# A change to a kernel

A Trainium2 kernel in raw Bass. Each change is traced through the code before it is run; then its result is given, and at the end why.

## The inputs

From the reference program:

~~~python
D_MODEL = 1024
BATCH = 1
SEQ = 512
DEPTH = 1
N_META = 16
D_MIX = D_MODEL
D_SC = D_MIX // 2
D_CF = D_MIX - D_SC
N_GROUPS_SC = 8
N_GROUPS_CF = 8
SC_WIDTH = 3
CF_WIDTH = 31
D_IN = 3 * D_SC + 2 * D_CF
PEER_HEADS = 8
PEER_N_KEYS = 128
PEER_N_EXPERTS = PEER_N_KEYS * PEER_N_KEYS
PEER_D_KEY = 256
PEER_D_HALF = PEER_D_KEY // 2
PEER_TOPK = 16
PEER_CHUNK = 256
EPS = 1e-6
FFN_HIDDEN = 2816
FFN_RESIDUAL_WEIGHT = 0.5
MLA_HEADS = 8
MLA_NOPE_DIM = 64
MLA_ROPE_DIM = 32
MLA_V_DIM = 64
Q_LORA_RANK = 192
KV_LORA_RANK = 128
ROPE_THETA = 10000.0
MAX_POS_OFFSET = 1024
FOX_HEADS = 8
FOX_HEAD_DIM = 64
FOX_WIDTH = FOX_HEADS * FOX_HEAD_DIM
FOX_BF_MIN = 1.0
FOX_BF_MAX = 6.0
MLA_WIDTH = MLA_HEADS * MLA_V_DIM
Q_BLOCK = 128
RMS_EPS = 1e-6
IN_SPLIT_SIZES = (Q_LORA_RANK, KV_LORA_RANK, MLA_ROPE_DIM,
                  FOX_WIDTH, FOX_WIDTH, FOX_WIDTH, FOX_HEADS,
                  D_MODEL, D_MODEL)
IN_WIDTH = sum(IN_SPLIT_SIZES)
_drawn_inputs = setup_inputs
def setup_inputs(seed=0):
    out = dict(first_inputs(seed))
    for name, value in second_inputs(seed + 1).items():
        if name != "x":
            out[name + "_2"] = value
    return out
def setup_inputs(seed=0):
    import zlib
    import numpy as np
    out = dict(_drawn_inputs(seed))
    spreads = {}
    factors = {'cf_ln_b': 2.936,
     'out_norm_g_sc': 3.05,
     'out_norm_g_cf': 2.974,
     'norm_ffn_g': 2.762,
     'ffn1_norm_2': 6.613,
     'mix_norm_2': 8.0,
     'mla_q_lat_norm_2': 8.0,
     'mla_kv_lat_norm_2': 8.0,
     'mla_q_nope_gain_2': 8.0,
     'mla_q_rope_gain_2': 8.0,
     'mla_k_nope_gain_2': 8.0,
     'mla_k_rope_gain_2': 8.0,
     'fox_q_gain_2': 8.0,
     'fox_k_gain_2': 8.0,
     'b_gate_2': 38.303,
     'ffn2_norm_2': 19.834}
    for name, (base, spread) in spreads.items():
        noise = np.random.default_rng([zlib.crc32(name.encode()), seed]).standard_normal(out[name].shape)
        drawn = base * np.exp(spread * noise) if base else spread * noise
        out[name] = __import__('jax').numpy.asarray(drawn.astype(out[name].dtype))
    for name, factor in factors.items():
        out[name] = (out[name] * factor).astype(out[name].dtype)
    return out
~~~

## The kernel

This version passes the check below. Parts that the changes do not touch are left out, as marked.

~~~python
from contextlib import ExitStack
import numpy as np
import concourse.bass as bass
from concourse import mybir
P = 128
F = mybir.dt.float32
U = mybir.dt.uint32
I32 = mybir.dt.int32
R = mybir.dt.float32r
BF = mybir.dt.bfloat16
ALU = mybir.AluOpType
ACT = mybir.ActivationFunctionType
# ... lines 13 to 36 left out
NCHUNK = lay(CHUNKS, [("cf", 4), ("sc", 4), ("bg", 2), ("wout", 4), ("wq", 8), ("keys", 1), ("f1", 22), ("d1", 12),
                      ("lat", 2), ("fqkv", 6), ("gate", 8), ("qb", 1), ("kvb", 1), ("br", 4), ("wo", 4),
                      ("f2", 22), ("d2", 12)])
CHUNKS["wr"] = (CHUNKS["wq"][0], 2)
def chain_order(p):
    def ffn(f, d):
        return [((f, i, p), 2048) for i in range(22)] + [((d, i, p), 1024 if i % 6 == 5 else 2048) for i in range(12)]
    return (ffn("f1", "d1") + [(("lat", i, p), 4 * 360) for i in range(2)]
            + [(("fqkv", i, p), 2048) for i in range(6)] + [(("gate", 0, p), 2048)]
            + [(("qb", 0, p), 1536), (("kvb", 0, p), 1024)] + [(("gate", i, p), 2048) for i in range(1, 8)] + [(("br", i, p), 2048) for i in range(4)]
            + [(("wo", i, p), 2048) for i in range(4)] + ffn("f2", "d2"))
# ... lines 48 to 51 left out
SPLIT_LATE = ("f1", "d1", "lat", "fqkv", "gate", "br", "wo", "f2", "d2")
# ... lines 53 to 60 left out
    W[_key] = Chunk(_i, _key, _n, len(SPLITS) if is_split(_key) else None)
    if is_split(_key):
        SPLITS.append(W[_key])
EARLY = sum(c.key[0] in SPLIT_NAMES for c in SPLITS)
NPAIR = 7
PAIRS = 512
HALF = 256
START_ROW = 264
PACE = ((64, 3.85), (25, 3.3), (28, 2.1), (36, 2.85), (22, 2.6), (64, 3.85), (PAIRS, 2.6))
def clock(row):
    at, left = 0.0, row - START_ROW
    if left < 0:
        return 2.6 * left
    for n, us in PACE:
        if left <= n:
# ... lines 76 to 82 stand in the diff
    ROUTES.append(list(range(_at, _at + _k)))
ROUTE_AT = [2 if _n < 8 else 0 for _n in range(32)]
UP_TO = [(sum(ON_PE[:i]), i - sum(ON_PE[:i])) for i in range(PAIRS + 1)]
class Use:
    def __init__(self, bank, before, nth, after, when):
        self.bank, self.before, self.nth, self.after, self.when = bank, before, nth, after, when
class Plan:
    def __init__(self):
        self.fills, self.outs, self.at, self.uses, self.clock = [0] * 8, [0] * 8, 0, {}, 0.0
    def add(self, stage, banks, us=0.0, told=True):
        n = sum(1 for k in self.uses if k[0] == stage)
        for j, b in enumerate(banks):
            self.fills[b] += told
            self.outs[b] += 1
            self.clock += us
            self.uses[stage, n + j] = Use(b, self.outs[b] - 1, self.fills[b], self.outs[b], self.clock)
# ... lines 99 to 109 left out
def plan_banks():
# ... lines 111 to 126 left out
    for t in range(3):
        p.add("mix", [6, 7] if t == 1 else [4, 5], told=False)
    p.clock = 0.0
    for x in "AB":
# ... lines 131 to 142 left out
        for stage, n, us in (("norm_m", 4, 1.5), ("lat", 2, 5.0), ("fq", 2, 7.0), ("ratem", x == "B", 0.0), ("fk", 2, 7.0),
                             ("cum", 1, 3.0), ("fv", 2, 7.0), ("tfq", 4, 1.0), ("tfk", 4, 2.0), ("tlat", 2, 1.0)):
            p.ring(stage + x, n, us)
        p.add("gate" + x, [4] if x == "A" else [5, 5], 6.0)
        p.add("look" + x, [0, 1] * 8, 3.3)
        p.add("look" + x, [0, 1] * 8, 6.2)
        p.add("turn" + x, [2, 3] * 16)
        p.add("prep" + x, [6, 7] * 8)
        for blk in range(4):
            p.add("o" + x, [4 + blk % 2], told=False)
            p.add("fin" + x, [4 + blk % 2], 2.0)
            if blk in (1, 2):
                p.add("gate" + x, [3 + blk])
        p.add("gate" + x, [6, 7, 6, 7, 6] if x == "A" else [6, 7, 6, 7])
        p.at = 0
# ... lines 158 to 163 stand in the diff
    for key, _ in ORDER:
        name, c, p = (*key, "")[:3]
        if name in ("cf", "sc"):
            ends[key] = (name, 4 * c + 3)
        elif name == "bg":
            ends[key] = (name, 2 * c + 1)
        elif name in ("wq", "wr"):
            ends[key] = ("q", 2 * CALL_KEYS.index(key) + 1)
        elif name in ("f1", "f2"):
            ends[key] = ("up" + name[1] + p, c)
        elif name in ("d1", "d2") and c % 6 == 5:
            ends[key] = ("down" + name[1] + p, 2 * (c // 6) + 1)
        elif name == "lat" and c == 1:
            ends[key] = ("lat" + p, 1)
        elif name == "fqkv" and c % 2 == 1:
# ... lines 179 to 185 left out
        elif name == "wo" and c % 2 == 1:
            ends[key] = ("wo" + p, 2 * (c // 2) + 1)
# ... lines 188 to 206 left out
def program(nc, x, meta, wts, uv, rows, cols, pos, ident, tri, mask, out):
    with ExitStack() as ctx:
        def sb(name, shape, dt=F):
            return ctx.enter_context(nc.sbuf_tensor(name, shape, dt))
        def sem(name):
            return ctx.enter_context(nc.semaphore(name))
        B = plan_banks().uses
        bank = [ctx.enter_context(nc.psum_tensor(f"bank{i}", [P, 512], F)) for i in range(8)]
        full = [sem(f"bank{i}_full") for i in range(8)]
        outs = [sem(f"bank{i}_out") for i in range(8)]
# ... lines 217 to 220 left out
        idt = sb("idt", [P, P])
# ... lines 222 to 234 left out
        def ar(name, off, n, dt=F):
            assert off + n <= NA
            return nc.alloc_sbuf_tensor_at(name, [P, n], dt, offset=base + 4 * off)[:]
# ... lines 238 to 264 left out
        pairs_in = [sem(f"pair_landed{i}") for i in range(NPAIR)]
        dotted, diagd, v_used = sem("dotted"), sem("diag_made"), sem("v_used")
# ... lines 267 to 303 left out
        MISC, CHAIN, PAIR = 2048, 3584, RAW - 2048 * NPAIR
# ... lines 305 to 311 left out
        diag = [ar(f"diag{i}", CHAIN + 11264 + 128 * i, 128) for i in range(8)]
# ... lines 313 to 328 left out
        tact, wgt, minus = small(8), small(8), small(1)
        pair = [ar(f"pair{i}", PAIR + 2048 * i, 2048) for i in range(NPAIR)]
        LAYER = CHAIN + 6144
        assert LAYER + 12544 <= PAIR - 2048 + 2 * 256
# ... lines 333 to 336 left out
        FT = ar("ft", LAYER, 2048).rearrange("p (k t) -> p k t", k=8)
        H = ar("hidden", LAYER + 2048, 5632).rearrange("p (f t) -> p f t", f=22)
        frow = [ar(f"frow{i}", LAYER + 7680 + 1024 * i, 1024) for i in range(2)]
        fsg = [ar(f"fsg{i}", LAYER + 9728 + 256 * i, 256) for i in range(4)]
        QFT = ar("qft", LAYER + 2048, 2048).rearrange("p (h t) -> p h t", h=8)
        QMT = ar("qmt", LAYER + 4096, 2048).rearrange("p (h t) -> p h t", h=8)
        TMP = ar("tmp", LAYER + 6144, 1024)
        QM = [ar(f"qm{i}", LAYER + 7168 + 768 * i, 768).rearrange("p (h n) -> p h n", h=8) for i in range(2)]
        FQ = ar("fq", LAYER + 7168, 2 * 8 * 66).rearrange("p (t h n) -> p t h n", t=2, h=8)
        FK = ar("fk", LAYER + 8704, 2 * 8 * 66).rearrange("p (t h n) -> p t h n", t=2, h=8)
        YM = [ar(f"ym{i}", LAYER + 8704 + 512 * i, 512) for i in range(2)]
        PTB = {"A": [ar(f"pta{i}", LAYER + 9728 + 256 * i, 256) for i in range(4)],
               "B": [ar(f"ptb{i}", LAYER + 12544 + 512 * i if i < 3 else MISC, 512) for i in range(4)]}
        assert LAYER + 12544 + 3 * 512 <= PAIR
        PB = {"A": [rowt[:, 256 * i:256 * i + 256] for i in range(4)],
              "B": [rowt[:, 512 * i:512 * i + 512] for i in range(4)]}
        YFT = ar("yft", LAYER + 10752, 1024).rearrange("p (k t) -> p k t", k=4)
        LAT = ar("lat", LAYER + 10752, 2 * 360).rearrange("p (t n) -> p t n", t=2)
        QLT = ar("qlt", LAYER + 11776, 512).rearrange("p (k t) -> p k t", k=2)
        KLT = ar("klt", LAYER + 12288, 256)
        YMT = ar("ymt", LAYER + 2048, 1024).rearrange("p (k t) -> p k t", k=4)
        SIGS = {x: [ar(f"sig{x}{i}", LAYER + a, 256 * n) for i, (a, n) in enumerate(places)]
                for x, places in (("A", ((12544, 2), (3072, 4), (6144, 10))), ("B", ((9728, 4), (3072, 2), (6144, 10))))}
        SIG = {x: [s[:, a:a + 256] for s in pieces for a in range(0, s.shape[1], 256)] for x, pieces in SIGS.items()}
        MT = ar("mt", LAYER, 2048).rearrange("p (k t) -> p k t", k=8)
        def parted(name, hi, lo, k):
            return [ar(f"{name}_{x}", a, k * HALF, R).rearrange("p (k t) -> p k t", k=k) for x, a in (("hi", hi), ("lo", lo))]
        FT2, H2 = parted("ft", LAYER, 0, 8), parted("hidden", LAYER + 2048, PAIR, 22)
        YFT2, YMT2 = parted("yft", LAYER + 10752, MISC + 512, 4), parted("ymt", LAYER + 2048, PAIR, 4)
        MT2 = parted("mt", LAYER, 0, 8)
        ntmp = [ar(f"ntmp{i}", PAIR + 512 * i, 512) for i in range(4)]
        assert MISC + 512 + 1024 <= CHAIN and PAIR + 6144 <= LOW
        FTS = {"1": [FT2[0], ar("ft_early", LAYER + 10752, 8 * HALF, R).rearrange("p (k t) -> p k t", k=8)], "m": FT2, "2": FT2}
        nearly = [ar(f"nearly{i}", LAYER + 9728 + 512 * i, 512) for i in range(2)]
        rate_on = [rowt[:, P * i:P * i + P] for i in range(2)]
        RATE = {"1": rowt[:, HALF:2 * HALF], "2": rowt[:, HALF:2 * HALF], "m": ar("rate_m", LAYER + 14080, HALF)}
        assert LAYER + 14080 + HALF <= PAIR
        LF, LA, LB, CC = (small(32).rearrange("p (t h) -> p t h", t=4) for _ in range(4))
        PF = small(4)
        ANG, KI, RR, COS, SIN, SG1 = (small(64).rearrange("p (t n) -> p t n", t=4) for _ in range(6))
        KR, KR2 = (small(128).rearrange("p (t n) -> p t n", t=4) for _ in range(2))
        qs, qi_, qr_ = small(12), small(12), small(12)
        sm8 = [small(8) for _ in range(12)]
        mx, ls, li = ([small(8) for _ in range(2)] for _ in range(3))
        sqb = [TMP[:, 0:512], TMP[:, 512:1024]]
        def half(s):
            return hbufs[s % 4 if s < 8 else s % 2]
        def half_was(s):
            return s - 4 if s < 10 else s - 2
        def halves_of(s, k, kt, sl, n=2048):
            w = half(s)[:, :, 0:n].rearrange("p s (k n) -> p s k n", k=k)
# ... lines 388 to 392 left out
        def through(e, key):
# ... lines 394 to 396 left out
            else:
                e.wait_ge(full[B[end].bank], B[end].nth)
        def filled(e, stage, n):
            b = B[stage, n]
            e.wait_ge(full[b.bank], b.nth)
            return bank[b.bank], outs[b.bank]
        def taken(e, stage, n):
            b = B[stage, n]
            e.wait_ge(outs[b.bank], b.after)
        def row_used(e, i):
            if ON_PE[i]:
# ... lines 408 to 415 left out
        def loads(e):
# ... lines 417 to 427 left out
            e.dma_start(idt[:], ident[0]).then_inc(const_in, 16)
# ... lines 429 to 452 left out
        def products(e):
            def mm(o, a, b, start, stop):
                return e.matmul(o, a, b, start=start, stop=stop)
            def mm3(o, a, b, start, stop):
                mm(o, a[0], b[0], start, False)
                mm(o, a[0], b[1], False, False)
                return mm(o, a[1], b[0], False, stop)
            def fresh(stage, n):
                b = B[stage, n]
                if b.before:
                    e.wait_ge(outs[b.bank], b.before)
                return bank[b.bank], full[b.bank]
            def turned_rows(k, stage, i, src, n=P):
                e.wait_ge(n_row, NORMS[k] + i + 1)
                for q in range(2):
                    o, done = fresh(stage, 2 * i + q)
                    for j in range(4):
                        kt = 4 * q + j
                        ins = e.transpose(o[:, j * P:j * P + n], src[0:n, kt * P:(kt + 1) * P], idt[0:n, 0:n])
# ... lines 472 to 527 left out
            def mean_squares(stage, n, tiles, t0, squared_):
                o, done = fresh(stage, n)
                for t in tiles:
                    e.wait_ge(sq_wide, squared_ + t + 1)
                    for ct in range(4):
                        ins = mm(o[:, t - t0:t - t0 + 1], wide[t][:, ct * P:(ct + 1) * P], onest[:, 0:1], ct == 0, ct == 3)
                ins.then_inc(done, 1)
            def colsum(stage, srcs, ready):
                o, done = fresh(stage, 0)
                for ct in range(4):
                    ready(ct)
                    ins = mm(o[:], onest[:], srcs[ct], ct == 0, ct == 3)
# ... lines 540 to 549 left out
            def scores_in_steps(c):
# ... lines 551 to 555 left out
                for s in range(2):
                    o, done = fresh("q", 2 * c + s)
                    for kt in range(8):
                        ins = mm(o[:, cut], wv[:, kt, s * P:(s + 1) * P], HT[:, kt, cut], kt == 0, kt == 7)
# ... lines 560 to 565 left out
                for s in range(2):
                    taken(e, "q", 2 * c + s)
                    o, done = fresh("S", 2 * c + s)
                    for t_ in range(a, b_):
                        ins = mm(o[:, t_ * P:(t_ + 1) * P], q[:, s, t_ * P:(t_ + 1) * P], kv_[:, 2 * h + s, :], True, True)
# ... lines 571 to 577 left out
                turned_rows("hn", "hn", t, HN[t])
                if t == 0:
                    mean_squares("ms_cf", 1, (1, 2, 3), 1, 8)
                    taken(e, "hn", 1)
                    e.wait_ge(keys_in, 16)
                    scores(0, lambda: y_cf_part(2, (0,)))
                    y_cf_part(2, (1,))
                    y_cf_part(3)
            taken(e, "hn", 7)
            scores(1)
            def add_row(i):
                t = i // 128
                begun, done = UP_TO[128 * t][0] == UP_TO[i][0], UP_TO[i + 1][0] == UP_TO[128 * t + 128][0]
                e.wait_ge(diagd, UP_TO[i + 1][0])
                for h in range(2):
                    if begun:
                        fresh("mix", 2 * t + h)
# ... lines 595 to 601 stand in the diff
                    add_row(i)
                next(steps, None)
            def piece(key, k):
                c = W[key]
                if c.s is None:
                    e.wait_ge(w_in[c.slot], c.landed)
                    w = wbufs[c.slot][:, 0:c.n].rearrange("p (k n) -> p k n", k=k)
                    return lambda kt, sl: w[:, kt, sl]
                e.wait_ge(w_lo, 2 * c.s + 2)
                return lambda kt, sl: halves_of(c.s, k, kt, sl, c.n)
            def either(whole, halves, p):
                if p == "A":
                    return lambda kt, sl: whole[:, kt, sl]
                return lambda kt, sl: (halves[0][:, kt, sl], halves[1][:, kt, sl])
            def by(o, a, b, start, stop):
                return mm3(o, a, b, start, stop) if isinstance(a, tuple) else mm(o, a, b, start, stop)
            def rows_times(stage, n0, pieces, lhs, ready=None, width=512, by_tile=0):
# ... lines 619 to 622 left out
                for m, i in order:
                    key, nk = pieces[m]
                    w, kt0 = piece(key, nk), sum(n for _, n in pieces[:m])
                    if kt0 == 0:
                        fresh(stage, n0 + i)
                    for k_ in range(nk):
                        kt = kt0 + k_
                        if ready:
                            ready(i, kt)
                        ins = by(bank[use[i].bank][:, 0:width], lhs(kt, slice(i * P, (i + 1) * P)),
                                 w(k_, slice(0, width)), kt == 0, kt == total - 1)
                    if m == len(pieces) - 1:
                        ins.then_inc(full[use[i].bank], 1)
                    elif i == 1:
                        ins.then_inc(w_used, 1)
            def normed(k):
                for i in range(2):
                    turned_rows(k, "norm" + k if k[0] != "m" else "norm_" + k, i, frow[i])
                for n in range(4):
                    taken(e, "norm" + k if k[0] != "m" else "norm_" + k, n)
            def turned_unscaled(k, from_):
                stage = "norm" + k if k[0] != "m" else "norm_" + k
                for i in range(2):
                    if from_ is not None:
                        taken(e, from_, i)
                        taken(e, from_, 2 + i)
                    elif i == 0:
                        e.wait_ge(x2_done, T0["B"] + 1)
                    else:
                        e.wait_ge(added, UP_TO[PAIRS][1])
                    for q in range(2):
                        o, done = fresh(stage, 2 * i + q)
                        for j in range(4):
                            kt = 4 * q + j
                            ins = e.transpose(o[:, j * P:(j + 1) * P], resid[:, T0["B"] + i, kt * P:(kt + 1) * P], idt[:])
                        ins.then_inc(done, 1)
            def rates_out(k):
                o, done = fresh("rate" + k + "B", 0)
                e.wait_ge(rate_diag, 2 * "1m2".index(k) + 2)
                for i in range(2):
                    ins = mm(o[:, i * P:(i + 1) * P], ones1[:], rate_on[i], True, True)
                ins.then_inc(done, 1)
            def ffn(f, p):
                if p == "A":
                    normed(f"{f}{p}")
                else:
                    turned_unscaled(f"{f}{p}", None if f == 1 else "wo" + p)
                    e.wait_ge(ft_lo, 4 if f == 1 else 12)
                ft, hidden = either(FT, FTS[str(f)], p), either(H, H2, p)
                def made(kt):
                    if p == "A":
                        taken(e, f"up{f}{p}", kt)
                    else:
                        e.wait_ge(h_lo, 22 * (f - 1) + kt + 1)
                for c in range(22):
                    s = W[f"f{f}", c, p].s
                    if c or p == "A":
                        w = piece((f"f{f}", c, p), 8)
                    else:
                        e.wait_ge(w_lo, 2 * s + 1)
                        w = lambda kt, sl, s=s: halves_of(s, 8, kt, sl)
                    o, done = fresh(f"up{f}{p}", c)
                    for g in range(2):
                        for kt in range(8):
                            if c == g == 0 and kt == 4 and p == "B":
                                e.wait_ge(w_lo, 2 * s + 2)
                            ins = by(o[:, g * HALF:(g + 1) * HALF], w(kt, slice(g * P, (g + 1) * P)),
                                     ft(kt, slice(0, HALF)), kt == 0, kt == 7)
# ... lines 691 to 695 left out
                               None if h else lambda i, kt: made(kt), by_tile=2 if h and p == "B" else 0)
            def heads_turned(stage, n0, n, src):
                for q in range(2):
                    o, done = fresh(stage, n0 + q)
                    for j in range(4):
                        ins = e.transpose(o[0:n, j * P:(j + 1) * P], src[:, 4 * q + j, :], idt[:])
                    ins.then_inc(done, 1)
            def chain(p):
# ... lines 704 to 707 left out
                else:
                    turned_unscaled("m" + p, "down1" + p)
# ... lines 710 to 718 left out
                for i in range(2):
                    t = t0 + i
                    for j in range(t + 1):
                        ins = mm(o[:, i * 8:i * 8 + 8], (trit if j == t else ones1)[:], LF[:, j, :], j == 0, j == t)
# ... lines 723 to 731 left out
                for i in range(2):
                    o, done = fresh("tlat" + p, i)
                    e.transpose(o[:, 0:P], LAT[:, i, 0:128], idt[:])
                    e.transpose(o[0:64, P:2 * P], LAT[:, i, 128:192], idt[:])
                    e.transpose(o[:, 2 * P:3 * P], LAT[:, i, 192:320], idt[:]).then_inc(done, 1)
                attention(p, ft)
                for c in range(4):
# ... lines 739 to 743 left out
                    for j in range(4):
                        o, done = fresh("br" + p, 4 * c + j)
                        for kt in range(4):
                            ins = by(o[:, 0:HALF], w(kt, slice(j * P, (j + 1) * P)), yt(kt, slice(0, HALF)), kt == 0,
                                     kt == 3)
                        ins.then_inc(done, 1)
                for h in range(2):
                    rows_times("wo" + p, 2 * h, [(("wo", 2 * h, p), 4), (("wo", 2 * h + 1, p), 4)], mt,
                               None if h else lambda i, kt: e.wait_ge(m_add, 8 * nth + kt + 1),
                               by_tile=2 if h and p == "B" else 0)
                ffn(2, p)
            def prepared(p, n):
                nth, stage = NTH[p], "prep" + p
                if n in (0, 11):
# ... lines 758 to 760 left out
                    for h in range(2):
                        o, done = fresh(stage, PREP["q", i] + h)
                        mm(o[:, 0:384], QLT[:, 0, sl], w(0, slice(h * 384, (h + 1) * 384)), True, False)
                        mm(o[:, 0:384], QLT[0:64, 1, sl], w(1, slice(h * 384, (h + 1) * 384))[0:64], False, True).then_inc(done, 1)
                if n in (3, 14):
                    i = n // 14
                    sl, w = slice(i * P, (i + 1) * P), piece(("kvb", 0, p), 1)
                    for h in range(2):
                        o, done = fresh(stage, PREP["k", i] + h)
                        mm(o[:], KLT[:, sl], w(0, slice(h * 512, (h + 1) * 512)), True, True).then_inc(done, 1)
# ... lines 771 to 776 left out
            def attention(p, ft):
                t0, nth = T0[p], NTH[p]
                def gate(c, j):
                    w = piece(("gate", c, p), 8)
                    o, done = fresh("gate" + p, c) if j == 0 else (bank[B["gate" + p, c].bank], full[B["gate" + p, c].bank])
                    for kt in range(8):
                        ins = by(o[:, j * HALF:(j + 1) * HALF], w(kt, slice(j * P, (j + 1) * P)),
                                 ft(kt, slice(0, HALF)), kt == 0, kt == 7)
# ... lines 785 to 794 left out
                for n in range(38):
                    if n < 32:
# ... lines 797 to 806 left out
                        if p == "A":
                            mm(o[:, 0:w], qi, k_["A"][0:m, h, 0:w], True, False)
                        else:
                            mm(o[:, 0:HALF], qi, k_["A"][0:m, h, :], True, True)
                            mm(o[:, HALF:w], qi, k_["B"][0:m, h, 0:w - HALF], True, False)
                        mm(o[:, t * P:w], idb[:], maskb[:], False, True).then_inc(done, 1)
                    if 3 <= n < 35:
# ... lines 814 to 817 left out
                        for j in range(t + 1):
                            ins = e.transpose(o[:, j * P:(j + 1) * P], PB[p][r % 4][:, j * P:(j + 1) * P], idt[:])
# ... lines 820 to 824 left out
                    if 4 <= n < 36:
                        r = n - 4
                        which, t, h = r // 16, t0 + r % 16 // 8, r % 8
                        if h == 0:
                            fresh("o" + p, r // 8)
                        taken(e, "turn" + p, r)
                        o = bank[B["o" + p, r // 8].bank]
                        for j in range(t + 1):
                            vj = (VM if which else VV)["AB"[j // 2]][:, j % 2, h * 64:h * 64 + 64]
                            ins = mm(o[:, h * 64:h * 64 + 64], PTB[p][r % 4][:, j * P:(j + 1) * P], vj, j == 0, j == t)
                        ins.then_inc(mixed, 1)
                    if n >= 6 and (n - 6) % 8 == 7:
                        r = (n - 6) // 8
                        taken(e, "o" + p, r)
                        o, done = fresh("fin" + p, r)
                        for j in range(4):
# ... lines 841 to 846 stand in the diff
            def mine():
                e.wait_ge(v_step, vs_.n)
            def tt(o, a, b, op):
                return e.tensor_tensor(o, a, b, op)
            def ts(o, a, s1, s2, op0, op1=None):
                return e.tensor_scalar(o, a, s1, None, op0) if op1 is None else e.tensor_scalar(o, a, s1, s2, op0, op1)
            def stt(o, a, s, b, op0, op1):
                return e.scalar_tensor_tensor(out=o, in0=a, scalar=s, in1=b, op0=op0, op1=op1)
            def mean_of(k, i, n=P):
                c = NORMS[k] + i
                e.wait_ge(n_sq, c + 1)
                ts(nqs[0:n, c:c + 1], nss[0:n, c:c + 1], 1.0 / D, EPS, ALU.mult, ALU.add).then_inc(n_ms, 1)
            def turned_out(k, stage, i, gname, dst, tmps, n, off):
                ga = COLS[gname][0]
                for q in range(2):
# ... lines 862 to 899 left out
            e.tensor_copy(idb[:], idt[:]).then_inc(masks, 1)
# ... lines 901 to 961 left out
            def add_tile(stage, n, t, h, scale=None, after=None):
# ... lines 963 to 966 left out
                if scale is None:
                    tt(r, o[:], r, ALU.add).then_inc(out_, 1)
                else:
                    stt(r, o[:], scale, r, ALU.mult, ALU.add).then_inc(out_, 1)
# ... lines 971 to 1033 left out
            def ffn(f, p):
# ... lines 1035 to 1038 left out
                for c in range(22):
# ... lines 1040 to 1042 left out
                    tt(H[:, c, :], fsg[c % 4], o[:, HALF:2 * HALF], ALU.mult).then_inc(out_, 1)
# ... lines 1044 to 1050 left out
                add_tile(f"down{f}B", 2 * h + i, T0["B"] + i, h, hrs[:, 2 * (f - 1) + i:2 * (f - 1) + i + 1])
            def second_ffn(f):
                up = f"up{f}B"
                def multiplied(c):
                    o, out_ = filled(e, up, c)
                    e.wait_ge(silud, 44 + 22 * (f - 1) + c + 1)
                    tt(fsg[c % 4], fsg[c % 4], o[:, HALF:2 * HALF], ALU.mult).then_inc(out_, 1)
                taken(e, f"rate{f}B", 0)
                for c in range(22):
                    o, _ = filled(e, up, c)
                    tt(fsg[c % 4], o[:, 0:HALF], RATE[str(f)], ALU.mult).then_inc(h_scaled, 1)
# ... lines 1062 to 1177 left out
            def gate_scaled(c):
# ... lines 1179 to 1181 left out
                for piece in SIGS["B"]:
                    n = piece.shape[1] // HALF
                    if 0 <= first - at < n:
                        dst = piece[:, (first - at) * HALF:(first - at + 2) * HALF]
                    at += n
                tt(dst.rearrange("p (j t) -> p j t", j=2), o[:].rearrange("p (j t) -> p j t", j=2),
                   RATE["m"].unsqueeze(1).to_broadcast([P, 2, HALF]), ALU.mult).then_inc(out_, 1)
            def attention(p):
                t0, nth = T0[p], NTH[p]
                for n in range(38):
# ... lines 1192 to 1217 left out
                    if 4 <= n < 36 and (n - 4) % 8 == 7:
# ... lines 1219 to 1227 left out
                        tt(YM[a].rearrange("p (h n) -> p h n", h=8), bank[b.bank][:].rearrange("p (h n) -> p h n", h=8),
                           li[a].unsqueeze(2).to_broadcast([P, 8, 64]), ALU.mult).then_inc(outs[b.bank], 1)
            def chain(p):
# ... lines 1231 to 1309 left out
                for c in range(4):
                    for j in range(4):
# ... lines 1312 to 1316 left out
                        tt(sg, sg, o[:, 0:HALF], ALU.mult).then_inc(out_, 1)
# ... lines 1318 to 1330 left out
                for h in range(2 if p == "A" else 1):
                    split(after(("wo", 2 * h, p)))
                    for i in range(2):
                        yield when("wo" + p, 2 * h + i)
                        add_tile("wo" + p, 2 * h + i, t0 + i, h)
                    split(after(("wo", 2 * h + 1, p)))
                if p == "B":
                    add_tile("wo" + p, 2, t0, 1)
                    split(after(("wo", 2, p)), (0,))
                    add_tile("wo" + p, 3, t0 + 1, 1)
# ... lines 1341 to 1343 left out
                    split(after(("wo", 2, p)), (1,))
                    for i in range(2):
                        mean_of("2B", i)
                    split(after(("wo", 3, p)), (0,))
                    halved_rates("2B")
                    split(after(("wo", 3, p)), (1,))
# ... lines 1350 to 1433 left out
            def dot(i):
                b = pair[i % NPAIR]
                e.wait_ge(pairs_in[i % NPAIR], 16 * (i // NPAIR + 1))
                e.tensor_tensor_reduce(b[:, 0:1024], b[:, 0:1024], HN[i // 128], 1.0, 0.0, ALU.mult, ALU.add,
                                       actv[:, i % 8:i % 8 + 1]).then_inc(dotted, 1)
            def add_row(i):
                r = resid[:, i // 128, :]
                e.wait_ge(weighed, i + 1)
                if UP_TO[i][1]:
                    e.wait_ge(added, UP_TO[i][1])
                stt(r, pair[i % NPAIR][:, 1024:2048], wgt[:, i % 8:i % 8 + 1], r, ALU.mult, ALU.add).then_inc(added, 1)
            def mixed_in(t, n):
                used(n)
                for h in range(2):
                    b = B["mix", 2 * t + h]
                    r = resid[:, t, h * 512:(h + 1) * 512]
                    tt(r, bank[b.bank][:], r, ALU.add).then_inc(outs[b.bank], 1)
# ... lines 1451 to 1466 left out
            for n in range(32):
                for k in range(16):
                    if k % 8 == ROUTE_AT[n]:
                        steps = route(ROUTES[n][k // 8]) if k // 8 < len(ROUTES[n]) else iter(())
                    i = 16 * n + k
                    dot(i)
                    if i >= 2 and not ON_PE[i - 2]:
                        add_row(i - 2)
                    for _ in range(4):
                        next(steps, None)
                    if i == HALF + 12:
                        mixed_in(2, i - 1)
                        for h in range(2):
                            taken(e, "mix", 4 + h)
                    if n and n % 8 == 0:
                        if k == 1 and n <= 16:
                            mixed_in(n // 8 - 1, 16 * n)
                        if k == 4:
                            final_mean(n // 8 - 1)
# ... lines 1486 to 1491 stand in the diff
            split(EARLY, (0,))
            turned_gained("1B", 1, "g_fc", nearly)
            turned_rest("1B", 1, nearly)
            split(EARLY, (1,))
            final_mean(NT - 1)
            final_row(NT - 1)
            split(EARLY + 1, (0,))
            mean_of("1B", 1)
            split(EARLY + 1, (1,))
            c = NORMS["1B"] + 1
            e.wait_ge(n_rs, c + 1)
            tt(nrs[:, c:c + 1], nrs[:, c:c + 1], nrs[:, FINAL + 3:FINAL + 4], ALU.mult).then_inc(v_step, vs_.up())
            mine()
            halved_rates("1B")
            for _ in chain("B"):
                pass
        def scalar(e):
            ss = Count()
            def act(o, i, f, **kw):
                return e.activation(o, i, f, **kw)
            def rounded(s):
                if s is not None:
# ... lines 1514 to 1517 left out
                    for m in range(2):
                        cut = slice(m * c.n // 2, (m + 1) * c.n // 2)
                        act(half(s)[:, 0, cut], wbufs[c.slot][:, cut], ACT.Copy).then_inc(w_hi, 1)
# ... lines 1521 to 1525 left out
            def norm(k, stage, dst, tmps, rowbuf, sq, srcs, ready, mid):
                off = 0
                for i in range(len(srcs) + 2):
# ... lines 1529 to 1532 left out
                    if 1 <= i <= len(srcs):
# ... lines 1534 to 1538 left out
                        act(rowbuf[(i - 1) % 2][0:n, :], src, ACT.Copy, scale=nrs[0:n, c:c + 1]).then_inc(n_row, 1)
                    if i >= 2:
                        n = srcs[i - 2][1]
                        for q in range(2):
                            taken(e, stage, 2 * (i - 2) + q)
                            tv = tmps[q].rearrange("p (j n) -> p j n", j=4)[:, :, 0:n]
                            act(dst[:, 0, 4 * q:4 * q + 4, off:off + n], tv, ACT.Copy).then_inc(n_hi, 1)
# ... lines 1546 to 1551 left out
            def tap(dst, src, wname, k, ct, bias):
                w0 = COLS[wname][0] + ct * k
                w, s = colt[:, w0:w0 + 1], src[:, ct, 16:528]
                if bias is None:
                    act(dst[:, ct, :], s, ACT.Copy, scale=w).then_inc(first_tap, 1)
                else:
                    act(dst[:, ct, :], s, ACT.Identity, scale=w, bias=bias).then_inc(first_tap, 1)
# ... lines 1559 to 1576 left out
            for ct in range(4):
                for hf in range(2):
                    o, out_ = filled(e, "sc", 4 * ct + hf)
                    taken(e, *(("sc", 4 * (ct - 2) + 3) if ct >= 2 else ("cf", 4 * (ct + 2) + 1)))
                    act(tmpw[ct % 2][:, hf * 264:hf * 264 + 264], o[:, 0:264], ACT.Copy).then_inc(out_, 1)
# ... lines 1582 to 1586 left out
            def y_first(ct, src, gname):
                act(YT[:, 0, ct, :], src, ACT.Copy, scale=col(gname, ct % 4)).then_inc(y_hi, 1)
# ... lines 1589 to 1612 left out
            for ct in range(4):
                e.wait_ge(nrm, ct + 1)
                act(accs[ct], accs[ct], ACT.Silu, scale=col("ln_g", ct), bias=col("ln_b", ct)).then_inc(silu_cf, 1)
# ... lines 1616 to 1619 left out
            def normed(k, p, ready):
# ... lines 1621 to 1626 left out
                for i in range(2):
# ... lines 1628 to 1630 left out
                    act(frow[i], resid[:, t0 + i, :], ACT.Copy, scale=nrs[:, c:c + 1]).then_inc(n_row, 1)
            def turned_first(k, i, tmps):
                for n in (2 * i, 2 * i + 1):
                    q = n % 2
                    taken(e, "norm" + k if k[0] != "m" else "norm_" + k, n)
                    act(FTS[k[0]][0][:, 4 * q:4 * q + 4, i * P:(i + 1) * P],
                        tmps[n % len(tmps)].rearrange("p (j n) -> p j n", j=4), ACT.Copy).then_inc(ft_hi, 1)
            def rates_spread(k):
                for i in range(2):
# ... lines 1640 to 1643 left out
                    act(rate_on[i], idt[:], ACT.Copy, scale=nrs[:, c:c + 1]).then_inc(rate_diag, 1)
            def rates_in(k):
                o, out_ = filled(e, "rate" + k + "B", 0)
                act(RATE[k], o[:, 0:HALF], ACT.Copy).then_inc(out_, 1)
            def hidden_first(f, c):
                taken(e, f"up{f}B", c)
                act(H2[0][:, c, :], fsg[c % 4], ACT.Copy).then_inc(h_hi, 1)
            def ffn(f, p, ready):
# ... lines 1652 to 1655 left out
                for c in range(22):
                    yield when(f"up{f}{p}", c)
                    if p == "A":
# ... lines 1659 to 1661 left out
                        act(fsg[c % 4], o[:, 0:HALF], ACT.Silu).then_inc(silud, 1)
# ... lines 1663 to 1678 left out
            def heads_in(which, p):
                for i in range(2):
                    yield when(which + p, i)
                    o, out_ = filled(e, which + p, i)
                    act((FQ if which == "fq" else FK)[:, i, :, 0:64], o[:].rearrange("p (h n) -> p h n", h=8),
                        ACT.Copy, scale=rate_of(p, i)).then_inc(out_, 1)
            def heads_out(stage, n0, n, dst, i, gain):
                for q in range(2):
                    o, out_ = filled(e, stage, n0 + q)
                    act(dst[0:n, 4 * q:4 * q + 4, i * P:(i + 1) * P], o[0:n, :].rearrange("p (j t) -> p j t", j=4),
                        ACT.Copy, scale=col(gain, 0, n)).then_inc(out_, 1)
            def prepared(p, n):
                stage = "prep" + p
                if n in (1, 12):
                    i = n // 12
                    for h in range(2):
                        o, out_ = filled(e, stage, PREP["q", i] + h)
                        act(QM[0][:, 4 * h:4 * h + 4, :], o[:, 0:384].rearrange("p (h n) -> p h n", h=4),
                            ACT.Copy).then_inc(out_, 1)
                if n in (4, 15):
                    i = n // 15
                    e.wait_ge(kr_done, 2 * (NTH[p] + 1))
                    for h in range(2):
# ... lines 1702 to 1704 left out
                        act(d[:, :, 64:96], KR2[:, T0[p] + i, :].unsqueeze(1).to_broadcast([P, 4, 32]),
                            ACT.Copy).then_inc(s_step, ss.up())
                        act(VM[p][:, i, h * 256:(h + 1) * 256].rearrange("p (h n) -> p h n", h=4), src[:, :, 64:128],
                            ACT.Copy).then_inc(s_step, ss.up())
                        act(d[:, :, 0:64], src[:, :, 0:64], ACT.Copy).then_inc(out_, 1)
# ... lines 1710 to 1713 left out
            def gate_in(p, c):
                o, out_ = filled(e, "gate" + p, c)
                act(SIG[p][2 * c], o[:, 0:HALF], ACT.Identity, bias=col("bg", 2 * c)).then_inc(s_step, ss.up())
                act(SIG[p][2 * c + 1], o[:, HALF:2 * HALF], ACT.Identity, bias=col("bg", 2 * c + 1)).then_inc(out_, 1)
            def attention(p):
                t0, nth = T0[p], NTH[p]
                for n in range(38):
                    yield when("look" + p, min(n, 31))
                    if n < 32:
# ... lines 1723 to 1730 left out
                        act(PB[p][n % 4][:, 0:w], o[:, 0:w], ACT.Exp, bias=mx[a][:, h:h + 1], scale=-1.0,
                            accum_out=ls[a][:, h:h + 1]).then_inc(out_, 1)
                    if p == "A" and 3 <= n < 35:
# ... lines 1734 to 1738 left out
                        act(PTB[p][r % 4][:, 0:w], o[:, 0:w], ACT.Copy).then_inc(out_, 1)
# ... lines 1740 to 1747 left out
                    if n >= 6 and (n - 6) % 8 == 7:
# ... lines 1749 to 1752 left out
                        if p == "A":
                            act((YFT if blk < 2 else YMT)[:, :, i * P:(i + 1) * P], src, ACT.Copy).then_inc(out_, 1)
                        else:
                            act((YFT2 if blk < 2 else YMT2)[0][:, :, i * P:(i + 1) * P], src, ACT.Copy).then_inc(yt_hi, 1)
            def chain(p):
# ... lines 1758 to 1764 left out
                def mixers_done(i):
                    taken(e, "wo" + p, i)
                    taken(e, "wo" + p, 2 + i)
# ... lines 1768 to 1780 left out
                for i in range(2):
# ... lines 1782 to 1785 left out
                    act(LAT[:, i, :], o[:, 0:360], ACT.Copy, scale=rate_of(p, i)).then_inc(out_, 1)
# ... lines 1787 to 1790 left out
                def forgets():
# ... lines 1792 to 1794 left out
                    act(LB[:, two], LA[:, two], ACT.Exp, scale=-1.0).then_inc(s_step, ss.up())
# ... lines 1796 to 1821 left out
                for i in range(2):
                    yield when("fv" + p, i)
                    o, out_ = filled(e, "fv" + p, i)
                    act(VV[p][:, i, :], o[:], ACT.Copy, scale=rate_of(p, i)).then_inc(out_, 1)
# ... lines 1826 to 1831 left out
                for i in range(2):
# ... lines 1833 to 1835 left out
                    act(QLT[:, 0, sl], o[:, 0:P], ACT.Copy, scale=col("g_ql", 0)).then_inc(s_step, ss.up())
                    act(QLT[0:64, 1, sl], o[0:64, P:2 * P], ACT.Copy, scale=col("g_ql", 1, 64)).then_inc(s_step, ss.up())
                    act(KLT[:, sl], o[:, 2 * P:3 * P], ACT.Copy, scale=col("g_kv", 0)).then_inc(out_, 1)
# ... lines 1839 to 1854 left out
                for c in range(4):
                    rounded(after(("br", c, p)))
                    for n in range(4 * (c // 2), 4 * (c // 2) + 4 if p == "B" and c % 2 else 0):
                        e.wait_ge(mt_sum, n + 1)
                        act(MT2[0][:, n, :], SIG[p][n], ACT.Copy).then_inc(mt_hi, 1)
                for q in range(2):
                    rounded(after(("wo", q, p)))
                if p == "B":
                    mixers_done(0)
                    squared("2B", 0, resid[:, t0, :], frow[0])
                    rounded(after(("wo", 2, p)))
# ... lines 1866 to 1869 left out
                    rounded(after(("wo", 3, p)))
# ... lines 1871 to 1878 left out
            def scores_in_steps(c):
                h, a, b_ = CALLS[c]
                cut = slice(a * P, b_ * P)
                for s in range(2):
# ... lines 1883 to 1885 left out
                    act(QT[h % 2][:, s, cut], o[:, cut], ACT.Copy).then_inc(out_, 1)
                    yield
                for s in range(2):
                    o, out_ = filled(e, "S", 2 * c + s)
                    act(S[:, a:b_, 2 * h + s, :], o[:, cut].rearrange("p (t n) -> p t n", t=b_ - a),
                        ACT.Copy).then_inc(out_, 1)
# ... lines 1892 to 1899 left out
            def row_turned(t):
                for q in range(2):
                    o, out_ = filled(e, "hn", 2 * t + q)
                    act(HT[:, 4 * q:4 * q + 4, t * P:(t + 1) * P], o[:].rearrange("p (j n) -> p j n", j=4),
                        ACT.Copy).then_inc(out_, 1)
# ... lines 1905 to 1910 left out
            def gates(n):
                r = n % SLOTS
                e.wait_ge(topped, n + 1)
                act(sm[:, r, 0:1], gat[:, r, 0:1], ACT.Copy, scale=-1.0).then_inc(s_step, ss.up())
                e.wait_ge(s_step, ss.n)
                act(gat[:, r, :], gat[:, r, :], ACT.Exp, bias=sm[:, r, 0:1], accum_out=sm[:, r, 1:2]).then_inc(expd, 1)
            def final_row(t):
                if t < 3:
                    for h in range(2):
                        taken(e, "mix", 2 * t + h)
# ... lines 1921 to 1923 left out
            def weigh(i):
# ... lines 1925 to 1928 left out
                act(c_, a, ACT.Copy, scale=C0).then_inc(curved, 1)
                act(s_, a, ACT.Square, scale=0.044715 ** 0.5).then_inc(curved, 1)
                if k == 0:
                    e.wait_ge(gated, n + 1)
                act(h_, a, ACT.Copy, scale=gat[:, n % SLOTS, k:k + 1]).then_inc(curved, 1)
                e.wait_ge(curved, 4 * i + 2)
                act(t_, s_, ACT.Tanh, scale=c_, bias=c_).then_inc(curved, 1)
                e.wait_ge(curved, 4 * i + 4)
                act(wgt[:, j:j + 1], t_, ACT.Identity, scale=h_, bias=h_).then_inc(weighed, 1)
            gates(0)
            for t in (2, 3):
                row_squared(t)
            for t in (2, 3):
                row_turned(t)
            scores(1)
            first = Paced(chain("A"))
            for n in range(32):
                steps = scores_in_steps(n + 2) if n < 8 else iter(())
                for k in range(16):
                    i, j = 16 * n + k, (16 * n + k) % 8
                    weigh(i)
                    if ON_PE[i]:
                        if i >= 8:
                            e.wait_ge(v_used, UP_TO[i - 7][0])
                        e.wait_ge(weighed, i + 1)
                        act(diag[j], idt[:], ACT.Copy, scale=wgt[:, j:j + 1]).then_inc(diagd, 1)
                    if k in (5, 9, 13, 14):
                        next(steps, None)
                    for x, r in enumerate(ROUTES[n]):
                        if k == 6 + ROUTE_AT[n] + 8 * x:
                            gates(r)
                    if k == 2 and n and n % 8 == 0:
                        final_row(n // 8 - 1)
                    first.until(clock(i))
                    if i == PAIRS - 2:
                        row_used(e, PAIRS - 5)
                        rounded(EARLY)
            first.until(1e9)
            final_row(NT - 1)
            turned_first("1B", 1, nearly)
            rounded(EARLY + 1)
            e.wait_ge(x2_done, NT)
            squared("1B", 1, resid[:, 3, :], frow[1])
            rates_spread("1B")
            for _ in chain("B"):
                pass
        def pool(e):
# ... lines 1976 to 2032 left out
            for i in range(PAIRS):
# ... lines 2034 to 2037 left out
                if i >= NPAIR:
                    row_used(e, i - NPAIR)
                e.indirect_dma_start(pair[i % NPAIR], None, uv, bass.IndirectOffsetOnAxis(
                    ap=idx[:, n % SLOTS, k:k + 1], axis=0)).then_inc(pairs_in[i % NPAIR], 16)
# ... lines 2042 to 2068 left out
def arrange(i):
# ... lines 2070 to 2110 left out
    token_major("wo", a["w_o_2"][0])
# ... lines 2112 to 2159 left out
~~~

## The check

Each version is built for the chip and then run in the instruction-level simulator with its race detector on. The run must end, and the outputs must be finite and agree with the reference within bounds. A version can fail by a data race, a semaphore race, a deadlock, NaN or inf, wrong values, a read of memory that it has not written, or a refusal by the build. The simulator fills memory that was never written with NaN and refuses most reads of bytes that still belong to an earlier tile.

## Change 1, to the kernel above

~~~diff
--- before.py
+++ after.py
@@ -76,7 +76,8 @@
             break
         at, left = at + n * us, left - n
     return at + left * us
-ON_PE = [i < HALF + 8 and not (i < 128 and i % 4 == 3) for i in range(PAIRS)]
+LAST_ON_PE = 496
+ON_PE = [i < HALF + 8 and not (i < 128 and i % 4 == 3) or LAST_ON_PE <= i < PAIRS - 2 for i in range(PAIRS)]
 ROUTES, SLOTS = [], 16
 for _k in [1] * 8 + [2] * 8 + [1, 2, 1, 2, 1] + [0] * 11:
     _at = 1 + sum(len(r) for r in ROUTES)
@@ -158,6 +159,8 @@
         for stage, n, us in (("br", 16, 1.8), ("wo", 4, 7.0)):
             p.ring(stage + x, n, us)
         ffn(2)
+        if x == "A":
+            p.add("mix", [4, 5], told=False)
     return p
 def chunk_ends():
     ends, mids = {}, 0
@@ -595,7 +598,7 @@
                     b = B["mix", 2 * t + h]
                     ins = mm(bank[b.bank][:], diag[i % 8], pair[i % NPAIR][:, 1024 + h * 512:1536 + h * 512], begun, done)
                 ins.then_inc(v_used, 1)
-            for i in range(PAIRS):
+            for i in range(LAST_ON_PE):
                 if i % 16 == 0:
                     steps = scores_in_steps(i // 16 + 2) if i < 128 else iter(())
                 if ON_PE[i]:
@@ -841,6 +844,8 @@
                             ins = e.transpose(o[:, j * P:(j + 1) * P], YM[r % 2][:, j * P:(j + 1) * P], idt[:])
                         ins.then_inc(done, 1)
             chain("A")
+            for i in range(LAST_ON_PE, PAIRS - 2):
+                add_row(i)
             chain("B")
         def vector(e):
             vs_ = Count()
@@ -1486,6 +1491,7 @@
                         if k == 7:
                             final_row(n // 8 - 1)
                     first.until(clock(i))
+            mixed_in(3, PAIRS - 2)
             for i in (PAIRS - 2, PAIRS - 1):
                 add_row(i)
             first.until(1e9)
~~~

### Trace

1. Hunks in order.
 - `ON_PE` also becomes true for rows 496..509, which moves every `UP_TO` count from there on.
 - `plan_banks` adds `mix` uses 6 and 7 on banks 4 and 5 after `ffn(2)` of A, with `told=False`.
 - The tensor row loop stops at 496.
 - Tensor runs `add_row(496..509)` between the chains, touching `diag`, `pair`, `diagd`, `v_used`.
 - Vector runs `mixed_in(3, 510)` before `add_row(510)` and `add_row(511)`, touching `resid[:, 3, :]`, `outs[4]`, `outs[5]`.

2. Counts. Early PE rows number 264 - 32 = 232, so `UP_TO[496][0]` = 232 and `UP_TO[510][0]` = 246. `UP_TO[510][1]` = 264 and `UP_TO[512][1]` = 266. For i=496, t=3, `begun` compares `UP_TO[384][0]`=232 with 232: true, so `fresh("mix", 6)` and `fresh("mix", 7)` run and start is set. At 497 the comparison is 232 against 233: false. At 509, `done` compares 246 with 246: true. One group per bank, opened and closed once.

3. Banks. `fresh` waits `outs[b.bank]` for `b.before`, which counts every earlier evacuation of banks 4 and 5 in the plan. `mixed_in` supplies one `outs` increment per bank, matching `self.outs[b] += 1`; no `full` increment is made, matching `told=False`. Chain B's later waits count on that. Consistent.

4. Can the pair ring deadlock? Pool fills row 503 after `row_used(e, 496)`, which needs tensor past chain A. Vector reaches `dot(503)` after `first.until(clock(502))`. PACE gives 239 rows and 793.9 at row 503, so `clock(502)` = 790.05. Chain A's printed middle sums to 75+6+152+8+56.8 = 297.8. The `ffn` costs are left out; scaling from `wo` (4096 columns, 7.0) gives 6+154+77 = 237 each, about 772 in total. That lies below 790, so the last evacuations probably precede the block. The exact figure is not printed; a small risk remains.

5. Does `diag` overlap live data? `diag[i]` starts at CHAIN+11264 = LAYER+5120 and the eight end at LAYER+6144. `H` is LAYER+2048..7680, so they cover `H` tiles 12..15. Scalar writes `diag[0]` at row 496, after `weigh(496)`, which depends on vector's `dot(496)`, itself after `until(clock(495))` = 763.05. By the estimate, `down2A` use 2 is due near 752, so vector has waited on its full. Both row tiles appear to go piece by piece (`elif i == 1: ins.then_inc(w_used, 1)`), and matmuls finish in program order, so tiles 12..15 would have been read by then. The `order` lines are left out, so this rests on an estimate, with no direct wait on the write.

6. Reuse of `diag` within the new rows: 504 reuses slot 0 after `v_used` for `UP_TO[497][0]` = 233, that is row 496. Closed. Pair reuse goes through `row_used`; row 503 waits for row 496's products. Operands are fp32 SBUF into PSUM, the form already used.

7. Vector tail, run by hand. `mixed_in(3, 510)` calls `used`, whose body is left out, then issues two `tt(r, bank[b.bank][:], r, ALU.add).then_inc(outs[b.bank], 1)` over `resid[:, 3, 0:512]` and `resid[:, 3, 512:1024]`. The next instruction is from `add_row(510)`: `e.wait_ge(weighed, 511)`, `e.wait_ge(added, 264)`, then `stt(..., r, ...)`, reading and writing all of `resid[:, 3, :]`.

8. Does any wait cover the two adds? They increment only `outs[4]` and `outs[5]`. `added` at 264 was reached by row 495, before `mixed_in`. `weighed` at 511 comes from scalar's `weigh(510)`, which depends on `dot(510)`, issued before the adds. Neither waits for the new writes. For t=2 the code follows `mixed_in(2, i - 1)` with `taken(e, "mix", 4 + h)` for both halves; no such pair exists for 6 and 7.

9. Is queue order enough? The Trainium skill's VectorE page says the drain between operations does not make a same-engine read-after-write safe: the tail of a just-written tile is read stale unless a semaphore or another operation intervenes. Here the second add and the `stt` are adjacent. The suspicion stands: an unordered read and write of `resid[:, 3, :]`.

10. Weighing. The unordered `resid` access is present on every schedule, because no wait names it. The deadlock of step 4 would be met earlier but needs a clock sum well above the estimate. The `diag` overlap, if it fails, is also a data race. Forecast: the race detector reports a data race, most surely at vector's `add_row(510)` after `mixed_in(3, ...)`.

Verdict before the run: it fails with a data race (chance of passing: 7 in 100).

### Result

The version read memory that it had not written, or went out of bounds.

~~~text
RuntimeError: Attempt to read data for sbuf tensor hidden_123 (id: 94) accessed memory that's potentially conflicting with
  - diag0_89 (line 240, 
~~~

## Trying a fix

The message, cut after diag0_89, says that a read of hidden_123 met bytes of diag0_89. Step 5 located the overlap, but trusted the clock. diag0 starts at LAYER+5120, inside H, LAYER+2048..7680, at tile 12. Scalar writes it at row 496 with v_used 232 already met, so nothing orders it after the last of tensor's down2A products. A repair can supply that order: scalar finishes its steps due by down2A use 3, then waits for that bank's full; vector runs equally far. Moving diag needs unprinted free space. The same reliance on clocks could deadlock: tile 0 of norm1B is likely handled in generator A, so its transposes must precede tensor's late rows. Step 8's uncovered adds on resid also get both taken waits.

~~~diff
--- before.py
+++ after.py
@@ -653,4 +653,6 @@
                         e.wait_ge(x2_done, T0["B"] + 1)
                     else:
+                        for r in range(LAST_ON_PE, PAIRS - 2):
+                            add_row(r)
                         e.wait_ge(added, UP_TO[PAIRS][1])
                     for q in range(2):
@@ -845,6 +847,4 @@
                         ins.then_inc(done, 1)
             chain("A")
-            for i in range(LAST_ON_PE, PAIRS - 2):
-                add_row(i)
             chain("B")
         def vector(e):
@@ -1492,5 +1492,9 @@
                             final_row(n // 8 - 1)
                     first.until(clock(i))
+                    if i == LAST_ON_PE:
+                        first.until(B["down2A", 3].when)
             mixed_in(3, PAIRS - 2)
+            for h in range(2):
+                taken(e, "mix", 6 + h)
             for i in (PAIRS - 2, PAIRS - 1):
                 add_row(i)
@@ -1954,4 +1958,7 @@
                     i, j = 16 * n + k, (16 * n + k) % 8
                     weigh(i)
+                    if i == LAST_ON_PE:
+                        first.until(B["down2A", 3].when)
+                        filled(e, "down2A", 3)
                     if ON_PE[i]:
                         if i >= 8:
~~~

The full count of down2A use 3 comes after every product that reads H, so the first late diag write follows them. The taken waits close the access to resid. Both generators reach the same clock before row 497, so neither should starve the other. The risk lies in left-out lines: norm1B tile 0 must not use banks 4 and 5, whose planned order puts mix first, and another buffer may still overlap the late rows. A pass is somewhat likelier than not. Chance of passing: 60 in 100.

The patched version passed the check.

The pass confirms that the patched version no longer lets a `hidden` read meet `diag`; it was not run on a chip. The patch cures the fault and keeps the change, but holds row 496 until `down2A` use 3 is full. "Moving diag needs unprinted free space" is too strong: of the printed buffers, only `SIGS` of A earlier and `PTB` of B later use LAYER+12800..13824, after `ft_early`, though left-out lines may place others there. Where norm1B tile 0 is handled was guessed, and what `first.until` runs is in left-out lines; neither that hunk nor the `taken` pair was tested alone.

## Why change 1 failed

The rule comes from the check: it refuses most reads of bytes that another tensor has since overwritten. Once the bytes of `H` that a buffer covers are filled, the buffer may be written only after the last product that reads that filling. Before the change, every `diag` write came at row 263 or earlier, and nothing printed let one follow H's filling. A chip would be harmed too: a read in that order takes a diagonal matrix as hidden values, and no error is raised.

The trace in hindsight. Step 5 went wrong. It found that `diag` covers `H` tiles 12..15 and that there is "no direct wait on the write". It then let the overlap go on an estimate: `down2A` use 2 "near 752" against `clock(495)` = 763.05. That clock is 547.5 + 56 * 3.85 = 763.1, a slip that changes nothing; the 237 per FFN was scaled from another stage. The clock only decides which waits stand before `dot(496)` in vector's stream, so without the real costs the wait on `down2A` use 2 was not shown to be among them. The overlap had to count as open.

Step 10 ranked the later place first: row 496 precedes `mixed_in(3, PAIRS - 2)`. It also expected the overlap to show as a data race, where the checker refused the read.

Steps 7 to 9 name a second gap that stands in the code: no wait between the adds of `mixed_in(3, ...)` and the `stt` of `add_row(510)` covers those adds. The patched version closes it with `taken(e, "mix", 6 + h)`. Whether the checker would have reported it was not run.

To carry over. When a change has a compute engine write an aliased scratch buffer in a later phase, compute its address range against every buffer live then, and require that waits or explicit drains, directly or through a chain, order the write after the last read of each overlap. A pacing estimate does not close it.
